# A change to a kernel

A Trainium2 kernel in raw Bass. Each change is traced through the code before it is run; then its result is given, and at the end why.

## The inputs

From the reference program:

~~~python
D_MODEL = 1024
BATCH = 1
SEQ = 256
DEPTH = 1
RW_HEAD_DIM = 64
RW_WIDTH = D_MODEL // 2
RW_HEADS = RW_WIDTH // RW_HEAD_DIM
RW_DECAY_RANK = 64
RW_ICLR_RANK = 64
RW_GATE_RANK = 128
RW_GN_EPS = 64e-5
RET_QK_DIM = 64
RET_QK_WIDTH = D_MODEL // 2
RET_HEADS = RET_QK_WIDTH // RET_QK_DIM
RET_V_DIM = 2 * RET_QK_DIM
RET_V_WIDTH = RET_HEADS * RET_V_DIM
RET_CHUNK = 128
ROPE_BASE = 10000.0
RET_GN_EPS = 1e-5
D_FF = 2816
CONV_WIDTH = 3
RMS_EPS = 1e-6
RW_SIZES = (RW_WIDTH, RW_WIDTH, RW_WIDTH, RW_DECAY_RANK, RW_ICLR_RANK, RW_GATE_RANK)
RET_SIZES = (RET_QK_WIDTH, RET_QK_WIDTH, RET_V_WIDTH, RET_V_WIDTH)
RW_COLS = sum(RW_SIZES)
RET_COLS = sum(RET_SIZES)
IN_SIZES = (RW_COLS, RET_COLS, D_MODEL, D_MODEL)
IN_COLS = sum(IN_SIZES)
DEPTH_2 = 2
N_A_LAYERS = DEPTH_2 // 2
N_B_LAYERS = DEPTH_2 - N_A_LAYERS
SSM_EXPAND = 2
D_INNER = SSM_EXPAND * D_MODEL
SSM_HEAD_DIM = 64
SSM_HEADS = D_INNER // SSM_HEAD_DIM
SSM_GROUPS = 4
SSM_HPG = SSM_HEADS // SSM_GROUPS
def setup_inputs(seed=0):
    out = dict(first_inputs(seed))
    for name, value in second_inputs(seed + 1).items():
        if name != "x":
            out[name + "_2"] = value
    return out
def setup_inputs(seed=0):
    import zlib
    import numpy as np
    out = dict(_drawn_inputs(seed))
    spreads = {}
    factors = {'rw_w2': 8.0,
     'rw_lnx_b': 8.0,
     'ffn_conv_b': 6.115,
     'ssm_conv_b_2': 3.968,
     'kv_norm_w_2': 8.0,
     'k_norm_w_2': 8.0,
     'attn_norm_w_2': 8.0,
     'q_norm_w_2': 8.0,
     'attn_sinks_2': 34.393,
     'ple_norm_w_2': 8.0}
    for name, (base, spread) in spreads.items():
        noise = np.random.default_rng([zlib.crc32(name.encode()), seed]).standard_normal(out[name].shape)
        drawn = base * np.exp(spread * noise) if base else spread * noise
        out[name] = jnp.asarray(drawn.astype(out[name].dtype))
    for name, factor in factors.items():
        out[name] = (out[name] * factor).astype(out[name].dtype)
    return out
~~~

## The kernel

This version passes the check below. Parts that the changes do not touch are left out, as marked.

~~~python
from contextlib import ExitStack
import numpy as np
import concourse.bass as bass
from concourse import mybir
F32 = mybir.dt.float32
F32R = mybir.dt.float32r
I32 = mybir.dt.int32
ALU = mybir.AluOpType
ACT = mybir.ActivationFunctionType
AX = mybir.AxisListType
P = 128
D = 1024
KT = D // P
T = 256
# ... lines 15 to 18 left out
    row, col = r[:, None], r[None, :]
# ... lines 20 to 27 left out
        same = (row >> (k + 1)) == (col >> (k + 1))
# ... lines 29 to 35 left out
    where, at = {}, 0
# ... lines 37 to 43 left out
    def turned(name, w, c0, cols, first=0):
# ... lines 45 to 60 left out
        for part, c0 in (("g", 0), ("v", 2816)):
# ... lines 62 to 90 left out
    at, out = 0, {}
    for place, n in QUARTERS.items():
# ... lines 93 to 110 left out
def build(nc, io, out, where, ncols):
    ctx = ExitStack()
    with ctx:
# ... lines 114 to 116 left out
        def sem(name):
            if name not in sems:
                sems[name] = ctx.enter_context(nc.semaphore(name))
            return sems[name]
# ... lines 121 to 127 left out
        lora = sb("lora", [P, 2, 512])
# ... lines 129 to 143 left out
        def ar(at, *shape, of=arena):
            n = int(np.prod(shape))
            v = of[:, at:at + n]
            if len(shape) == 2:
                v = v.rearrange("p (a b) -> p a b", a=shape[0])
            if len(shape) == 3:
                v = v.rearrange("p (a b c) -> p a b c", a=shape[0], b=shape[1])
            if len(shape) == 4:
                v = v.rearrange("p (a b c d) -> p a b c d", a=shape[0], b=shape[1], c=shape[2])
            return v
# ... lines 154 to 165 left out
        pr = ar(2048, 14, 257)
        ld, av, kn = ar(5648, 4, 256), ar(6672, 4, 256), ar(7696, 4, 256)
        qr, kr = ar(9232, 2, 512), ar(10256, 2, 512)
        cc, gT = ar(11280, 4, 256), ar(12304, 4, 256)
        zr = ar(13328, 4, 2, 256)
        bt, kt = ar(15376, 4, 2, P), ar(16400, 4, 2, P)
        vrow, yrow = ar(17424, 2, 512), ar(5648, 2, 512)
# ... lines 173 to 177 left out
        lor = ar(22032, 2, 256)
# ... lines 179 to 223 left out
        mean, var, rs8 = sm(8, 2, 32), sm(72, 2, 32), sm(136, 2, 32)
# ... lines 225 to 230 left out
        angn = sm(1160, 4, 32)
# ... lines 232 to 245 left out
        colat, at = {}, 0
# ... lines 247 to 251 left out
        def pc(name, j, r0=0):
            a = colat[(name, r0)] + j
            return cols[:, a:a + 1]
# ... lines 255 to 275 left out
        def tiles(ap, n):
# ... lines 277 to 283 left out
        def take(pe, key, bank):
            if uses[bank]:
                pe.wait_ge(psum_emptied[bank], uses[bank])
            uses[bank] += 1
            use_of[key] = (bank, uses[bank])
            return PS[bank]
        def fill(ins, key):
            ins.then_inc(psum_full[use_of[key][0]], 1)
        def full(eng, key):
            bank, n = use_of[key]
            eng.wait_ge(psum_full[bank], n)
            return PS[bank]
        def empty(ins, key):
            ins.then_inc(psum_emptied[use_of[key][0]], 1)
        def emptied(eng, *keys):
            for key in keys:
                bank, n = use_of[key]
                eng.wait_ge(psum_emptied[bank], n)
# ... lines 302 to 306 left out
        HEADS = [4 if n == 0 else 2 for n, _, _, _ in UNITS]
        block = ctx.enter_context(nc.Block())
        @block.tensor
        def _(pe):
            mm = pe.matmul
# ... lines 312 to 407 left out
            def column_turns(g):
                pe.wait_ge(sem(f"stage_landed{g}"), 16 * len(STAGES[g]))
                n = sum(p[2] for p in STAGES[g])
                turns(("cols", g), 4 + g % 4 if g else 0, [stage[0:n, g, :]])
# ... lines 412 to 415 left out
            def dense(place):
                for m in range(*quarters[place]):
                    name, (half, r) = DENSE[m // 8], divmod(m % 8, 4)
                    i, kk = divmod(r, 2)
                    key = lambda t: (name, t)
                    if half == kk == 0:
                        dense_banks[i] = take(pe, key(i), 6 + i)
                    w = unit(f"{name}.{half}")
                    for k in (2 * kk, 2 * kk + 1):
                        last = mm3(dense_banks[i][:, :], both(xT, every, 4 * half + k, slice(i * P, i * P + P)),
                                   both(w, every, k, every), half + k == 0, half == 1 and k == 3)
                    if half and kk:
# ... lines 428 to 436 stand in the diff
                if m == 0:
                    column_turns(1)
# ... lines 439 to 452 stand in the diff
                    ps = take(pe, ("ss",), 6)
                    for i in range(2):
                        for p in range(4):
                            last = mm(ps[:, 8 * i + 2 * p:8 * i + 2 * p + 2], ex[:, p, P * i:P * i + P],
                                      const("blk")[:, 0:P:64], start=True, stop=True)
# ... lines 458 to 464 stand in the diff
                        ps = take(pe, ("kn", q), 4 + q)
                        for e in range(2):
                            p = 2 * q + e
                            for i in range(2):
                                last = mm(ps[:, T * e + P * i:T * e + P * i + P],
                                          kwide[:, i, P * p:P * p + P], ident, start=True, stop=True)
                        fill(last, ("kn", q))
            dense("bonus")
            pe.wait_ge(sem("rk_ready"), 4)
            for q in range(2):
                ps = take(pe, ("bs", q), 4 + q)
# ... lines 476 to 480 left out
            for i in range(2):
                turns(("vT", i), 2 + i, [pr[:, 8 + p, 1 + P * i:1 + P * i + P] for p in range(4)])
            dense("decayed")
            pe.wait_ge(sem("decayed"), 1)
            for n in range(2):
                if n == 0:
                    turns(("kbT", 0), 2, [kt[:, p, 0, :] for p in range(4)])
                    turns(("kbT", 1), 3, [bt[:, p, 0, :] for p in range(4)])
                for hd in range(8):
                    p, o = hd // 2, hd % 2
                    r = slice(64 * o, 64 * o + 64)
# ... lines 492 to 503 stand in the diff
                    for q in range(2):
                        pe.wait_ge(sem("lk_ready"), 12 * n + 2 * (k - 1) + q + 1)
                        if k > 1:
                            emptied(pe, ("x", n, k - 1, q), ("xt", n, k - 1, q))
                        ps = take(pe, ("t1", n, k, q), 4 + q)
                        for e in range(4):
                            last = mm(ps[:, P * e:P * e + P], lk[:, 4 * q + e, :], inv[:, 4 * q + e, :],
                                      start=True, stop=True)
                        fill(last, ("t1", n, k, q))
                    dense(("t", n, k))
                    for q in range(2):
                        emptied(pe, ("t1", n, k, q))
                        for key, a, b, bank in ((("x", n, k, q), invT, t1, 2 * q), (("xt", n, k, q), t1, invT, 2 * q + 1)):
# ... lines 517 to 519 left out
                            for e in range(4):
                                hd = 4 * q + e
# ... lines 522 to 534 left out
                for p in range(4):
                    if n:
                        mm(ps[:, P * p:P * p + P], zr[:, p, n, 0:P], s0[:, p, :], start=True, stop=False)
                    for o in range(2):
                        hd = 2 * p + o
# ... lines 540 to 552 left out
                for p in range(4):
                    if n:
                        mm(ps[:, P * p:P * p + P], zr[:, p, n, P:2 * P], s0[:, p, :], start=True, stop=False)
                    for o in range(2):
                        hd = 2 * p + o
# ... lines 558 to 578 left out
            def outputs_of(n):
# ... lines 580 to 582 left out
                for g in range(2):
                    ps = take(pe, ("o", n, g), 4 + g)
                    for e in range(2):
# ... lines 586 to 588 left out
                        for o in range(2):
                            hd = 2 * p + o
# ... lines 591 to 610 left out
            pe.wait_ge(sem("y_rows"), 2)
# ... lines 612 to 687 left out
            def spread(z):
# ... lines 689 to 692 left out
                for e in range(4):
                    hd = 8 * g + 4 * hf + e
# ... lines 695 to 697 left out
            def diagonal(g, n):
                pe.wait_ge(sem("wT_ready"), 4 * g + 2 * n + 2)
                ps = take(pe, ("yd", g, n), 6 + n)
                for e in range(8):
                    hd = 8 * g + e
# ... lines 703 to 844 left out
            def scores(z):
# ... lines 846 to 930 left out
        def _(pool):
# ... lines 932 to 945 left out
            pool.dma_start(lora[0:64, 0, :], io["rw_w2"][0]).then_inc(sem("lora_landed"), 16)
            pool.dma_start(lora[64:128, 0, :], io["rw_a2"][0]).then_inc(sem("lora_landed"), 16)
            pool.dma_start(lora[:, 1, :], io["rw_g2"][0]).then_inc(sem("lora_landed"), 16)
            def spread_row(dst, src, s):
                pool.dma_start(dst, src.partition_broadcast(P)).then_inc(sem(s), 16)
# ... lines 951 to 979 left out
        def _(act):
            chain = [0]
            def link(ins):
                chain[0] += 1
                ins.then_inc(sem("act_chain"), 1)
                act.wait_ge(sem("act_chain"), chain[0])
# ... lines 986 to 1006 left out
            def root_table():
                A(sm(76, 1), eps6, ACT.Sqrt)
            xs_count = [0]
            def row_sums(n, i):
# ... lines 1011 to 1017 left out
                A(rstd[:, i:i + 1], ssq[:, i:i + 1], ACT.Sqrt, scale=1.0 / D, bias=eps6).then_inc(sem("root"), 1)
# ... lines 1019 to 1021 left out
            def post_sums(key, n, i):
# ... lines 1023 to 1026 left out
                A(halfsq[:, i:i + 1], ssq[:, z:z + 1], ACT.Identity, scale=1.0 / D, bias=eps6).then_inc(sem("post_half"), 1)
# ... lines 1028 to 1034 left out
            def post_norm(key, m, n):
                root_table()
# ... lines 1037 to 1039 left out
            def copy(dst, key, w=512, func=ACT.Copy, part_=P):
                ps = full(act, key)
                empty(A(dst, ps[0:part_, 0:w], func), key)
            act.wait_ge(sem("eps_set"), 1)
            A(rstd[:, 3:4], eps6, ACT.Sqrt)
            norm(0)
# ... lines 1046 to 1062 stand in the diff
                elif name[1] == "v":
                    f = int(name[2])
                    copy(vr[:, i, 512 * f:512 * f + 512], (name, i))
                elif name[1] == "g":
                    f = int(name[2])
                    copy(gr[:, i, 512 * f:512 * f + 512], (name, i), func=ACT.Silu)
                else:
                    f = int(name[2])
                    copy(sg[:, i, f // 2, 512 * (f % 2):512 * (f % 2) + 512], (name, i), func=ACT.Sigmoid)
            act.wait_ge(sem("keep_ready"), 1)
            for m, j in enumerate(RW):
                for c in (2 * j, 2 * j + 1):
                    ps = full(act, ("rw", c))
                    A(pr[:, c, 1:257], ps[:, 0:T], ACT.Identity, scale=keep[:, c:c + 1]).then_inc(sem("rw_kept"), 1)
                split_to(f"rw{j}", 2)
                if m == 1:
                    act.wait_ge(sem("shifted"), 2)
# ... lines 1080 to 1106 stand in the diff
                        full(act, ("kn", q))
                    A(ex3[:, :, :], cc[:, :, :], ACT.Exp, scale=K_DECAY).then_inc(sem("e_done"), 1)
                    full(act, ("ss",))
                    A(ex[:, :, :], ld[:, :, :], ACT.Exp, scale=K_DECAY).then_inc(sem("e_done"), 1)
# ... lines 1111 to 1116 left out
            dense("values")
            for i in range(2):
                copy(vrow[:, i, :], ("vT", i))
            dense("decayed")
# ... lines 1121 to 1127 stand in the diff
                    dense(("t", n, k))
                    dense(("x", n, k))
                    if n == 0 and k == 3:
                        act.wait_ge(sem("angles"), 1)
                        A(cosd[:, :, 0:32], angn[:, :, :], ACT.Sin).then_inc(sem("trig"), 1)
                        A(sind[:, :, 32:64], ang[:, :, :], ACT.Sin).then_inc(sem("trig"), 1)
                if n:
                    for dst, key in ((qT, "qT"), (kTr, "kTr")):
                        for i in range(2):
                            ps = full(act, (key, i))
                            empty(A(dst[:, :, P * i:P * i + P], ps[:, :].rearrange("p (a b) -> p a b", a=4), ACT.Copy),
                                  (key, i))
                copy(rhs[:], ("rhs", n))
                dense(("rhs", n))
                copy(sa[:], ("sa", n))
# ... lines 1143 to 1166 stand in the diff
                    dense_out(name, 0 if r == 6 else 1)
                if r in (4, 8):
                    split_to(f"{name}.{r // 4 - 1}", 2)
# ... lines 1170 to 1216 left out
            for c in range(24):
# ... lines 1218 to 1222 left out
                A(cacc[:, c % 4, :], ps[:, 0:T], ACT.Identity, bias=scb(c), scale=scw(3, c)).then_inc(sem("stap0"), 1)
# ... lines 1224 to 1230 left out
                if c == 15:
# ... lines 1232 to 1235 left out
                    A(adt[:, :, :], adt[:, :, :], ACT.Ln, bias=1.0).then_inc(sem("dt_log"), 1)
# ... lines 1237 to 1253 left out
            def group_squares(g, i):
                act.wait_ge(sem("yz_ready"), 2 * g + i + 1)
                A(xd[:, i, 512 * g:512 * g + 512], xs[:, i, 512 * g:512 * g + 512], ACT.Square,
                  accum_out=mean[:, i, g:g + 1]).then_inc(sem("yg_sq"), 1)
            def group_root(g):
                act.wait_ge(sem("yg_sq"), 2 * g + 2)
                A(var[:, :, g], mean[:, :, g], ACT.Sqrt, scale=1.0 / 512, bias=eps6).then_inc(sem("yg_root"), 1)
# ... lines 1261 to 1268 left out
            for z, (g, n, hf) in enumerate(STEPS):
# ... lines 1270 to 1272 left out
                for e in range(4):
                    hd = 8 * g + 4 * hf + e
# ... lines 1275 to 1301 left out
            def embed(m):
                n = 3 if m == 0 else 5
                before = "so7" if m == 0 else "ao3"
# ... lines 1305 to 1333 left out
            def head_squares(sq, key, width):
                ps = full(act, key)
                A(sq, ps[:, 0:width], ACT.Square).then_inc(sem("hn_sq"), 1)
            def head_root(count, heads_):
                act.wait_ge(sem("hn_in"), count)
                A(rs8[:, :, heads_], var[:, :, heads_], ACT.Sqrt).then_inc(sem("hn_root"), 1)
# ... lines 1340 to 1363 left out
            def exps(z):
                n, u, o, gh = UNITS[z]
                hd, w = 8 * u + 4 * o + 2 * gh, 512 // HEADS[z]
# ... lines 1367 to 1405 left out
        def _(ve):
            chain = [0]
            def link(ins):
                chain[0] += 1
                ins.then_inc(sem("ve_chain"), 1)
                ve.wait_ge(sem("ve_chain"), chain[0])
            TT, TS, STT = ve.tensor_tensor, ve.tensor_scalar, ve.scalar_tensor_tensor
            mul, add, sub, mx_ = ALU.mult, ALU.add, ALU.subtract, ALU.max
            def bc(a, *shape):
                return a.broadcast_to(list(shape))
# ... lines 1416 to 1433 left out
            def columns(g):
                m = sum(p[2] for p in STAGES[g])
                ps = full(ve, ("cols", g))
                empty(ve.tensor_copy(cols[:, STAGE_AT[g]:STAGE_AT[g] + m], ps[:, 0:m]), ("cols", g))
                emptied(ve, ("cols", g))
            def row_scale(n, i):
                ve.wait_ge(sem("root"), 2 * n + i + 1)
                link(ve.reciprocal(rstd[:, i:i + 1], rstd[:, i:i + 1]))
                TS(hs[:, i, :], h[:, i, :], rstd[:, i:i + 1], None, mul).then_inc(sem("rows_scaled"), 1)
            def scale(n, i, x, w, r0=0):
                for q in range(2):
# ... lines 1445 to 1448 left out
                    TT(four(hs[:, i, 512 * q:512 * q + 512]), four(ps), bc(g.unsqueeze(2), P, 4, P), mul)                         .then_inc(sem("xT_scaled"), 1)
            def lower_rows(n, i, x):
                for q in range(2):
# ... lines 1452 to 1454 left out
                    TT(x[1][c], four(hs[:, i, 512 * q:512 * q + 512]), x[0][c].bitcast(F32), sub)                         .then_inc(sem("xT2_lower_ready" if x is xT2 else "xT_lower_ready"), 1)
# ... lines 1456 to 1458 left out
            def post_rows(key, m, i):
# ... lines 1460 to 1470 left out
                STT(out=h[:, i, :], in0=tmph[:, i, :], scalar=rstd[:, 2 + i:3 + i], in1=h[:, i, :], op0=mul, op1=add)                     .then_inc(sem("h_ready"), 1)
# ... lines 1472 to 1497 left out
            dense_at = [0]
            def dense(place):
                before, after = quarters[place]
                until = max(before, after - 3)
                for m in range(dense_at[0] + 1, until + 1):
                    name, r = DENSE[(m - 1) // 8], (m - 1) % 8 + 1
                    if r in (4, 8):
                        split_to(f"{name}.{r // 4 - 1}", 2)
                dense_at[0] = max(dense_at[0], until)
            def angles():
                ve.wait_ge(sem("consts_landed"), 16)
                ve.wait_ge(sem("pos_landed"), 32)
                link(ve.tensor_copy(posf[:, :], posi[:, :]))
# ... lines 1511 to 1517 stand in the diff
                for piece in (c1, c2, two_pi - c1 - c2):
                    link(STT(out=ang[:, :, :], in0=angn[:, :, :], scalar=-piece, in1=ang[:, :, :], op0=mul, op1=add))
                link(TS(ang[:, :, :], ang[:, :, :], 3.1415925, -3.1415925, ALU.min, mx_))
                link(TS(angn[:, :, :], ang[:, :, :], float(np.pi / 2), None, add))
                link(TS(cosd[:, :, 32:64], angn[:, :, :], float(np.pi), -two_pi, ALU.is_gt, mul))
                link(TT(angn[:, :, :], angn[:, :, :], cosd[:, :, 32:64], add))
                TS(angn[:, :, :], angn[:, :, :], 3.1415925, -3.1415925, ALU.min, mx_).then_inc(sem("angles"), 1)
            def angle_rows():
                ve.wait_ge(sem("trig"), 2)
                link(ve.tensor_copy(cosd[:, :, 32:64], cosd[:, :, 0:32]))
                link(TS(sind[:, :, 0:32], sind[:, :, 32:64], -1.0, None, mul))
            for m, j in enumerate(RW):
                for c in ((13, 12) if m == 0 else (2 * j, 2 * j + 1)):
                    ps = full(ve, ("rw", c))
                    ve.wait_ge(sem("rw_kept"), 2 * m + 2)
                    ins = STT(out=pr[:, c, 2:257], in0=ps[:, 0:T - 1], scalar=pc("rw_mu", c), in1=pr[:, c, 2:257],
                              op0=mul, op1=add)
                    ins.then_inc(sem("shifted"), 1)
# ... lines 1536 to 1553 stand in the diff
                            ins = ve.tensor_tensor_scan(cc[:, p, c], bc(const("ones")[:, 0:1], P, P), ld[:, p, c], 0.0,
                                                        mul, add)
                            ins.then_inc(sem("scan"), 1)
                    ve.wait_ge(sem("knorm_root"), 1)
                    ve.reciprocal(kroot[:, :, :], kroot[:, :, :]).then_inc(sem("knorm_ready"), 1)
# ... lines 1559 to 1562 left out
                    link(TT(c4, c4, bc(mid.unsqueeze(2), P, 8, P), sub))
                    link(TT(ld[:, :, :], cc[:, :, :], ld[:, :, :], sub))
                    ve.nop().then_inc(sem("cum_ready"), 1)
                    TT(fcol[:, :], fcol[:, :], cc[:, :, 127], add).then_inc(sem("fcol_in"), 1)
# ... lines 1567 to 1585 left out
            TT(ld[:, :, :], kn[:, :, :], av[:, :, :], mul).then_inc(sem("kav"), 1)
# ... lines 1587 to 1597 left out
                if p % 2:
                    empty(ins, ("bs", p // 2))
            dense("decayed")
# ... lines 1601 to 1626 stand in the diff
                    ps = full(ve, ("m", n, hd))
                    if n and hd == 0:
                        full(ve, ("y", 0))
                    empty(TT(mats[:, hd, :, :].rearrange("p (a b) c -> p a (b c)", a=2),
                             ps[:, :].rearrange("p (a b) -> p a b", a=2), bc(both_masks.unsqueeze(1), P, 2, 2 * P), mul),
                          ("m", n, hd))
                emptied(ve, *[("m", n, hd) for hd in range(8)])
# ... lines 1634 to 1638 left out
                TT(invT[:, :, :], mats[:, :, 0, :], bc(const("off0").unsqueeze(1), P, 8, P), mul).then_inc(sem("inv_masked"), 1)
                emptied(ve, ("L", n, 0), ("L", n, 1))
                ve.wait_ge(sem("inv_masked"), n + 1)
                TT(inv[:, :, :], inv[:, :, :], bc(ident.unsqueeze(1), P, 8, P), add).then_inc(sem("inv_halves"), 1)
                ve.wait_ge(sem("inv_halves"), n + 1)
                TT(invT[:, :, :], invT[:, :, :], bc(ident.unsqueeze(1), P, 8, P), add).then_inc(sem("inv_start"), 1)
                dense(("L", n))
                ve.wait_ge(sem("inv_start"), n + 1)
                for k in range(1, LEVELS):
                    for q in range(2):
                        for key, dst in ((("x", n, k, q), inv), (("xt", n, k, q), invT)):
# ... lines 1650 to 1652 left out
                            ps = full(ve, key)
                            d = dst[:, 4 * q:4 * q + 4, :]
                            empty(TT(d, d, four(ps), add), key)
# ... lines 1656 to 1670 stand in the diff
                    emptied(ve, ("st",))
                    ve.wait_ge(sem("f_done"), 1)
                    for p in range(4):
                        ins = TS(s0[:, p, :], s0[:, p, :], fcol[:, p:p + 1], None, mul)
                        ins.then_inc(sem("s0c"), 1)
                    ve.wait_ge(sem("s0c"), 4)
# ... lines 1677 to 1700 stand in the diff
                TT(t1_, x, bc(cosd[:, tab, :].unsqueeze(1), P, n, 64), mul)
                TT(t2_[:, :, 0:32], x[:, :, 32:64], bc(sind[:, tab, 0:32].unsqueeze(1), P, n, 32), mul)
                return TT(t2_[:, :, 32:64], x[:, :, 0:32], bc(sind[:, tab, 32:64].unsqueeze(1), P, n, 32), mul)
            for g in range(2):
                ps = full(ve, ("R", g))
                empty(TT(rst[:, 2 * g:2 * g + 2, :], four(ps, 2), bc(const("blkret").unsqueeze(1), P, 2, 256), mul),
                      ("R", g))
            dense("R")
            for n in range(2):
                for o in range(2):
# ... lines 1711 to 1714 left out
                    for p in range(4):
                        hd = 2 * p + o
                        ins = STT(out=sT[:, hd, :], in0=ps[:, P * p:P * p + P], scalar=float(GAMMA[hd] ** -128.0),
# ... lines 1718 to 1737 stand in the diff
                    ins = TS(yrw[:, p, P * i:P * i + P], ps[:, P * p:P * p + P], pc("rw_lnx_w", p), pc("rw_lnx_b", p),
                             mul, add)
                empty(ins, ("yT", i))
            emptied(ve, ("yT", 0), ("yT", 1))
# ... lines 1742 to 1748 stand in the diff
            TT(yrwT[1][:, :, :], yrw[:, :, :], yrwT[0][:, :, :].bitcast(F32), sub).then_inc(sem("yrwT_ready"), 1)
            output_norm(1)
            for m in range(dense_at[0] + 1, 81):
# ... lines 1752 to 1768 left out
            def merge(i):
# ... lines 1770 to 1774 left out
                TT(mrow[:, i, :], mrow[:, i, :], mtmp.rearrange("p a b -> p (a b)"), add).then_inc(sem("merged"), 1)
# ... lines 1776 to 1825 left out
            TS(masks[:, 1, :], const("incl"), 1.0, 2.0 ** 100, sub, mul).then_inc(sem("mask_parts"), 1)
            TS(masks[:, 2, :], const("strict"), 1.0, 2.0 ** 100, sub, mul).then_inc(sem("mask_parts"), 1)
            TS(masks[:, 3, :], const("strict"), -(2.0 ** 100), None, mul).then_inc(sem("mask_parts"), 1)
# ... lines 1829 to 1839 left out
            def step_logs():
# ... lines 1841 to 1843 left out
                TT(adt[:, :, :], dtv[:, :, :], bc(arow.unsqueeze(1), P, 2, 32), mul).then_inc(sem("adt_ready"), 1)
# ... lines 1845 to 1875 left out
            def skip_rows(i):
                TT(hv(xs[:, i, :]), hv(xs[:, i, :]), bc(dsk_.unsqueeze(2), P, 32, 64), mul).then_inc(sem("skipped"), 1)
# ... lines 1878 to 1880 left out
            TT(hv(xdd[:]), hv(xd[:, 0, :]), bc(dte.unsqueeze(2), P, 32, 64), mul).then_inc(sem("xd_ready"), 1)
# ... lines 1882 to 1892 left out
            def weigh(z):
# ... lines 1894 to 1897 left out
                TT(wT[:, n, 4 * hf:4 * hf + 4, :], eT2[:, z % 2, :].rearrange("p (a b) -> p a b", a=4),
                   bc(cbm[:, n, P * g:P * g + P].unsqueeze(1), P, 4, P), mul).then_inc(sem("wT_ready"), 1)
# ... lines 1900 to 1927 left out
            def group_scale(g):
                ve.wait_ge(sem("yg_root"), g + 1)
                link(ve.reciprocal(var[:, :, g], var[:, :, g]))
                for i in range(2):
                    c = slice(512 * g, 512 * g + 512)
                    TS(xs[:, i, c], xs[:, i, c], var[:, i, g:g + 1], None, mul).then_inc(sem("yg_rows"), 1)
# ... lines 1934 to 1987 left out
            def embed(m):
                n = 3 if m == 0 else 5
                key, before = ("so", "so7") if m == 0 else ("fo", "ao3")
# ... lines 1991 to 2001 left out
                for f in range(2):
                    if f == 0:
                        split_to(f"pg{m}0.1")
                    for i in range(2):
# ... lines 2006 to 2012 left out
                        TT(h[:, i, c], h[:, i, c], tmph[:, i, c], add).then_inc(sem("out_ready") if m else sem("ple_joined"), 1)
# ... lines 2014 to 2035 left out
            def head_sums(sq, heads_, count, done, scale_):
# ... lines 2037 to 2040 left out
                TS(var[:, :, heads_], var[:, :, heads_], scale_ / 64, scale_ * 1e-6, mul, add).then_inc(sem("hn_in"), 1)
            def head_scales(heads_, count):
                ve.wait_ge(sem("hn_root"), count)
                link(ve.reciprocal(rs8[:, :, heads_], rs8[:, :, heads_]))
            def key_rows():
# ... lines 2046 to 2051 left out
                for i in range(2):
                    c = slice(512, 768)
                    link(rope_products(heads(kvr[:, i, 0:256], 4), 4, i, heads(at1[:, i, c], 4), heads(at2[:, i, c], 4)))
                    TT(akr[:, i, :], at1[:, i, c], at2[:, i, c], add).then_inc(sem("ak_tiles"), 1)
                ve.wait_ge(sem("ak_tiles"), 2)
                ve.nop().then_inc(sem("ak_rows"), 1)
            def query_rope(u, i):
# ... lines 2059 to 2064 left out
                dst = aqr[:, i, c].rearrange("p (g o d) -> p o g d", g=4, o=2)
                for o in range(2):
                    TT(dst[:, o, :, :], src[0][:, o, :, :], src[1][:, o, :, :], add).then_inc(sem("aq_parts"), 1)
# ... lines 2068 to 2085 left out
            def softmax_in(z):
                n, u, o, gh = UNITS[z]
                nh, w = (4, P) if n == 0 else (2, 2 * P)
                hd = 8 * u + 4 * o + 2 * gh
# ... lines 2090 to 2094 left out
                TT(dsk[:, z, 0:nh], sinks[:, hd:hd + nh], m, add).then_inc(sem("sub_ready"), 1)
            def softmax_out(z):
                n, u, o, gh = UNITS[z]
                nh = 4 if n == 0 else 2
                hd = 8 * u + 4 * o + 2 * gh
# ... lines 2100 to 2160 left out
~~~

## The check

Each version is built for the chip and then run in the instruction-level simulator with its race detector on. The run must end, and the outputs must be finite and agree with the reference within bounds. A version can fail by a data race, a semaphore race, a deadlock, NaN or inf, wrong values, a read of memory that it has not written, or a refusal by the build. The simulator fills memory that was never written with NaN and refuses most reads of bytes that still belong to an earlier tile. The race detector takes semaphore waits and drains, with what follows from them, as order. Queue order serves between TensorE's matmuls and transposes, except in the row-tile case below; on another engine it does not order a compute instruction's write after an earlier compute instruction's read, whatever the distance. It also counts as data races, when nothing orders them, two engines on one PSUM bank and 32-partition quadrant, reads included; two matmuls from different row tiles of one tiling mode into one bank and quadrant; and two Pool instructions in which different Q7 cores both read or both write the same 16 partitions, the cores being counted from each operand's start partition. A wait on an engine's compute instruction covers its earlier compute instructions. Most reads of SBUF or PSUM bytes last written under another tensor's name are refused, padding included.

## Change 1, to the kernel above

~~~diff
--- before.py
+++ after.py
@@ -428,9 +428,6 @@
                         fill(last, key(i))
                     if i and kk:
                         used(f"{name}.{half}", *((last,) if half == 0 else (None, key(1))))
-            def lora_product(name, p, bank, a, b):
-                ps = take(pe, (name, p), bank)
-                fill(mm(ps[:, 0:T], a, b, start=True, stop=True), (name, p))
             for m, j in enumerate(RW):
                 turned(f"rw{j}", [("rw", 2 * j), ("rw", 2 * j + 1)], (2 * (m % 2), 2 * (m % 2) + 1),
                        0 if m == 0 else None)
@@ -439,14 +436,18 @@
                 if m == 1:
                     column_turns(2)
                     column_turns(3)
+                    column_turns(4)
                 if m == 2:
-                    column_turns(4)
                     pe.wait_ge(sem("lora_landed"), 48)
                     pe.wait_ge(sem("lora_in"), 2)
-                    for p in range(4):
-                        c = slice(P * p, P * p + P)
-                        lora_product("w", p, 4 + p % 2, lora[0:64, 0, c], lor[0:64, 0, :])
-                        lora_product("a", p, 6 + p % 2, lora[64:128, 0, c], pr[64:128, 12, 1:257])
+                    for q in range(2):
+                        for name, bank, r, x in (("w", 4, slice(0, 64), lor[0:64, 0, :]),
+                                                 ("a", 6, slice(64, 128), pr[64:128, 12, 1:257])):
+                            ps = take(pe, (name, q), bank + q)
+                            for e in range(2):
+                                last = mm(ps[:, T * e:T * e + T], lora[r, 0, P * (2 * q + e):P * (2 * q + e) + P], x,
+                                          start=True, stop=True)
+                            fill(last, (name, q))
                 if m == 3:
                     pe.wait_ge(sem("consts_landed"), 16)
                     pe.wait_ge(sem("kk_squared"), 4)
@@ -458,7 +459,8 @@
                     fill(last, ("ss",))
                 if m == 4:
                     for p in range(4):
-                        lora_product("g", p, 6 + p % 2, lora[:, 1, P * p:P * p + P], lor[:, 1, :])
+                        ps = take(pe, ("g", p), 4 + p)
+                        fill(mm(ps[:, 0:T], lora[:, 1, P * p:P * p + P], lor[:, 1, :], start=True, stop=True), ("g", p))
                 if m == 5:
                     pe.wait_ge(sem("knorm_wide"), 1)
                     for q in range(2):
@@ -492,12 +494,13 @@
                     ps = take(pe, ("m", n, hd), hd % 4)
                     mm(ps[:, 0:256], bt[r, p, n, :], zr[r, p, n, :], start=True, stop=True)
                     fill(mm(ps[:, 256:512], kt[r, p, n, :], zr[r, p, n, :], start=True, stop=True), ("m", n, hd))
-                for o in range(2):
-                    r = slice(64 * o, 64 * o + 64)
-                    ps = take(pe, ("L", n, o), 4 + o)
-                    for p in range(4):
-                        last = mm(ps[:, P * p:P * p + P], zr[r, p, n, 0:P], bt[r, p, n, :], start=True, stop=True)
-                    fill(last, ("L", n, o))
+                    if hd in (3, 5):
+                        o = hd // 5
+                        r = slice(64 * o, 64 * o + 64)
+                        ps = take(pe, ("L", n, o), 4 + o)
+                        for p in range(4):
+                            last = mm(ps[:, P * p:P * p + P], zr[r, p, n, 0:P], bt[r, p, n, :], start=True, stop=True)
+                        fill(last, ("L", n, o))
                 dense(("L", n))
                 pe.wait_ge(sem("inv_start"), n + 1)
                 for k in range(1, LEVELS):
@@ -1046,17 +1049,17 @@
             split_to(f"rw{RW[0]}", -1)
             norm_upper(0)
             split_to(f"rw{RW[1]}")
-            dense_at = [0]
-            def dense(place, behind=3):
+            dense_at, outs_at = [0], [0]
+            def dense(place, behind=3, outs_behind=3):
                 before, after = quarters[place]
-                until = max(before, after - behind)
-                for m in range(dense_at[0] + 1, until + 1):
+                outs, until = max(before, after - min(behind, outs_behind)), max(before, after - behind)
+                for m in range(min(dense_at[0], outs_at[0]) + 1, outs + 1):
                     name, r = DENSE[(m - 1) // 8], (m - 1) % 8 + 1
-                    if r in (6, 8):
+                    if r in (6, 8) and m > outs_at[0]:
                         dense_out(name, 0 if r == 6 else 1)
-                    if r in (4, 8):
+                    if r in (4, 8) and dense_at[0] < m <= until:
                         split_to(f"{name}.{r // 4 - 1}", 2)
-                dense_at[0] = max(dense_at[0], until)
+                outs_at[0], dense_at[0] = max(outs_at[0], outs), max(dense_at[0], until)
             def dense_out(name, i):
                 if name in ("rq", "rk"):
                     copy((qr if name == "rq" else kr)[:, i, :], (name, i))
@@ -1080,27 +1083,29 @@
                     A(lor[:, 1, :], pr[:, 13, 1:257], ACT.Sigmoid).then_inc(sem("lora_in"), 1)
                     A(lor[0:64, 0, :], pr[0:64, 12, 1:257], ACT.Tanh).then_inc(sem("lora_in"), 1)
                 if m == 2:
+                    for q in range(2):
+                        for name, dst in (("w", ld), ("a", av)):
+                            ps = full(act, (name, q))
+                            for e in range(2):
+                                p = 2 * q + e
+                                ins = A(dst[:, p, :], ps[:, T * e:T * e + T], ACT.Sigmoid, bias=pc(f"rw_{name}0", p))
+                            empty(ins, (name, q))
                     for p in range(4):
                         act.wait_ge(sem("shifted"), 3 + p)
                         A(ex[:, p, :], pr[:, 4 + p, 1:257], ACT.Square, scale=pc("rw_k_k", p)).then_inc(sem("kk_squared"), 1)
-                    for p in range(4):
-                        ps = full(act, ("w", p))
-                        empty(A(ld[:, p, :], ps[:, 0:T], ACT.Sigmoid, bias=pc("rw_w0", p)), ("w", p))
-                        ps = full(act, ("a", p))
-                        empty(A(av[:, p, :], ps[:, 0:T], ACT.Sigmoid, bias=pc("rw_a0", p)), ("a", p))
                 if m == 3:
                     act.wait_ge(sem("knorm_in"), 1)
                     A(kroot[:, :, :], knorm[:, :, :], ACT.Sqrt).then_inc(sem("knorm_root"), 1)
-                    emptied(act, ("a", 0), ("a", 1), ("a", 2), ("a", 3))
+                    emptied(act, ("a", 0), ("a", 1))
                     for p in range(4):
                         A(ex2[:, p, :], av[:, p, :], ACT.Identity, scale=pc("rw_k_a", p), bias=om[:, p:p + 1]) \
                             .then_inc(sem("ka"), 1)
                 if m == 4:
+                    for p in range(4):
+                        copy(gT[:, p, :], ("g", p), T)
                     act.wait_ge(sem("knorm_ready"), 1)
                     A(kwide.rearrange("p i (a b) -> p i a b", a=8), kroot.unsqueeze(3).broadcast_to([P, 2, 8, 64]), ACT.Copy) \
                         .then_inc(sem("knorm_wide"), 1)
-                    for p in range(4):
-                        copy(gT[:, p, :], ("g", p), T)
                 if m == 6:
                     act.wait_ge(sem("cum_ready"), 1)
                     for q in range(2):
@@ -1121,7 +1126,7 @@
             copy(krow[:], ("kbT", 0))
             copy(brow[:], ("kbT", 1))
             for n in range(2):
-                dense(("L", n))
+                dense(("L", n), outs_behind=0)
                 for k in range(1, LEVELS):
                     for q in range(2):
                         copy(t1[:, 4 * q:4 * q + 4, :], ("t1", n, k, q))
@@ -1143,24 +1148,25 @@
                 dense(("sa", n))
                 copy(yrow[:, n, :], ("y", n))
                 dense(("y", n))
+            def norm_root(count, i, m, c0=0):
+                act.wait_ge(sem("gn_var"), count)
+                A(rs8[:, i:m, c0:c0 + 8], var[:, i:m, c0:c0 + 8], ACT.Sqrt).then_inc(sem("gn_root"), 1)
             dense("R")
-            dense(("scores", 0))
+            dense(("scores", 0), 0)
             for n in range(2):
                 for g in range(2):
                     copy(orow[:, n, 512 * g:512 * g + 512], ("o", n, g))
                 if n == 0:
                     dense(("scores", 1))
-            def norm_root(count, i, m):
-                act.wait_ge(sem("gn_var"), count)
-                A(rs8[:, i:m, 0:8], var[:, i:m, 0:8], ACT.Sqrt).then_inc(sem("gn_root"), 1)
-            norm_root(1, 0, 2)
+                    root_table()
+                    norm_root(2, 0, 2, 8)
+            norm_root(3, 0, 1)
             dense("o")
             dense("yT", 0)
-            norm_root(2, 0, 1)
             dense("end")
             act.wait_ge(sem("yrw_ready"), 1)
             A(yrwT[0][:, :, :], yrw[:, :, :], ACT.Copy).then_inc(sem("yrwT_upper"), 1)
-            norm_root(3, 1, 2)
+            norm_root(4, 1, 2)
             for m in range(dense_at[0] + 1, 81):
                 name, r = DENSE[(m - 1) // 8], (m - 1) % 8 + 1
                 if r in (6, 8):
@@ -1511,7 +1517,9 @@
                 link(TT(ang[:, :, :], bc(posf[:, :].unsqueeze(2), P, 4, 32), bc(const("inv").unsqueeze(1), P, 4, 32), mul))
                 magic = 1.5 * 2.0 ** 23
                 link(TS(angn[:, :, :], ang[:, :, :], 1.0 / (2 * np.pi), magic, mul, add))
-                link(TS(angn[:, :, :], angn[:, :, :], magic, None, sub))
+                TS(angn[:, :, :], angn[:, :, :], magic, None, sub).then_inc(sem("turns_counted"), 1)
+            def angles_left():
+                ve.wait_ge(sem("turns_counted"), 1)
                 two_pi = 2 * np.pi
                 c1 = float(np.float32(6.28125))
                 c2 = float((two_pi - c1) // 2.0 ** -19 * 2.0 ** -19)
@@ -1536,18 +1544,17 @@
                 for c in (2 * j, 2 * j + 1):
                     ve.wait_ge(sem("shifted"), 2 * m + 2)
                     empty(ve.nop(), ("rw", c))
-                if m == 2:
-                    columns(4)
                 split_to(f"rw{j}", 2)
                 if m == 1:
                     columns(2)
                     columns(3)
+                    columns(4)
                 if m == 3:
                     ps = full(ve, ("ss",))
                     empty(TS(knorm[:, :, :], ps[:, 0:16].rearrange("p (a b) -> p a b", a=2), 1e-24, None, mx_), ("ss",))
                     emptied(ve, ("ss",))
                     ve.nop().then_inc(sem("knorm_in"), 1)
-                    emptied(ve, ("w", 0), ("w", 1), ("w", 2), ("w", 3))
+                    emptied(ve, ("w", 0), ("w", 1))
                     for p in range(4):
                         for n in range(2):
                             c = slice(P * n, P * n + P)
@@ -1601,26 +1608,43 @@
             incl = const("incl")
             both_masks = consts[:, where["strict"][0]:where["strict"][0] + 2 * P]
             h8 = lambda a, n=8: a[:, :, :].rearrange("p i (a b) -> p i a b", a=n)
-            def rope_tile(x, n, tab, t1_, t2_, dst):
+            def rope_tile(x, n, tab, t1_, t2_, dst, joined):
                 c = bc(cosd[:, tab, :].unsqueeze(1), P, n, 64)
                 s1 = bc(sind[:, tab, 0:32].unsqueeze(1), P, n, 32)
                 s2 = bc(sind[:, tab, 32:64].unsqueeze(1), P, n, 32)
-                TT(t1_, x, c, mul)
-                TT(t2_[:, :, 0:32], x[:, :, 32:64], s1, mul)
-                link(TT(t2_[:, :, 32:64], x[:, :, 0:32], s2, mul))
-                link(TT(dst, t1_, t2_, add))
-            def rope_piece(z):
+                if not joined:
+                    TT(t1_, x, c, mul)
+                    TT(t2_[:, :, 0:32], x[:, :, 32:64], s1, mul)
+                    TT(t2_[:, :, 32:64], x[:, :, 0:32], s2, mul).then_inc(sem("rope_parts"), 1)
+                else:
+                    link(TT(dst, t1_, t2_, add))
+            def rope_piece(z, joined):
                 x, g = ((qr, "gq"), (kr, "gk"))[z // 2]
                 i = z % 2
                 emptied(ve, ("rq", i), ("rk", i))
                 t = [ro[:, m, :].rearrange("p (a b) -> p a b", a=8) for m in range(2)]
                 v = h8(x)[:, i, :, :]
-                rope_tile(v, 8, i, t[0], t[1], v)
+                if joined:
+                    ve.wait_ge(sem("rope_parts"), z + 1)
+                rope_tile(v, 8, i, t[0], t[1], v, joined)
+                if not joined:
+                    return
                 ins = TT(v, v, bc(const(g).unsqueeze(2), P, 8, 64), mul)
                 if z % 2:
                     ins.then_inc(sem("qk_rope"), 1)
                 else:
                     link(ins)
+            def centre(x, sq, i, w, eps, c0=0):
+                c = slice(c0, c0 + 8)
+                link(ve.tensor_reduce(mean[:, i, c], x, AX.X, add))
+                link(TS(mean[:, i, c], mean[:, i, c], 1.0 / w, None, mul))
+                link(TT(x, x, bc(mean[:, i, c].unsqueeze(2), P, 8, w), sub))
+                link(TT(sq, x, x, mul))
+                link(ve.tensor_reduce(var[:, i, c], sq, AX.X, add))
+                TS(var[:, i, c], var[:, i, c], 1.0 / w, eps, mul, add).then_inc(sem("gn_var"), 1)
+            def centre_recurrent(i):
+                emptied(ve, ("y", i))
+                centre(yrow[:, i, :].rearrange("p (a b) -> p a b", a=8), ar(512 * i, 8, 64), i, 64, 64e-5, 8)
             ve.wait_ge(sem("decayed"), 1)
             for n in range(2):
                 for hd in range(8):
@@ -1656,15 +1680,21 @@
                         if k < LEVELS - 1:
                             emptied(ve, ("x", n, k, q))
                         emptied(ve, ("xt", n, k, q))
+                    if n and 1 < k < 6:
+                        rope_piece(k - 2, True)
                     dense(("t", n, k))
                     if n and k < 5:
-                        rope_piece(k - 1)
+                        rope_piece(k - 1, False)
                     dense(("x", n, k))
                     if n == 0 and k == 1:
                         angles()
+                    if n == 0 and k == 2:
+                        angles_left()
                     if n == 0 and k == 4:
                         angle_rows()
                 dense(("rhs", n))
+                if n:
+                    centre_recurrent(0)
                 if n == 0:
                     ps = full(ve, ("st",))
                     empty(TT(s0[:, :, :], four(ps), bc(const("blk").unsqueeze(1), P, 4, P), mul), ("st",))
@@ -1677,24 +1707,6 @@
                     ve.nop().then_inc(sem("state_ready"), 1)
                 dense(("sa", n))
                 dense(("y", n))
-            def centre(x, sq, tiles, n, w, eps, count):
-                for i in tiles:
-                    ins = ve.tensor_reduce(mean[:, i, 0:n], x[:, i, :, :], AX.X, add)
-                link(ins)
-                both_ = slice(tiles[0], tiles[-1] + 1)
-                link(TS(mean[:, both_, 0:n], mean[:, both_, 0:n], 1.0 / w, None, mul))
-                for i in tiles:
-                    ins = TT(x[:, i, :, :], x[:, i, :, :], bc(mean[:, i, 0:n].unsqueeze(2), P, n, w), sub)
-                link(ins)
-                for i in tiles:
-                    ins = TT(sq[:, i, :, :], x[:, i, :, :], x[:, i, :, :], mul)
-                link(ins)
-                for i in tiles:
-                    ins = ve.tensor_reduce(var[:, i, 0:n], sq[:, i, :, :], AX.X, add)
-                link(ins)
-                TS(var[:, both_, 0:n], var[:, both_, 0:n], 1.0 / w, eps, mul, add).then_inc(sem("gn_var"), 1)
-                ve.wait_ge(sem("gn_root"), count)
-                link(ve.reciprocal(rs8[:, both_, 0:n], rs8[:, both_, 0:n]))
             def by_head(a, w):
                 return a[:, :, 0:8 * w].rearrange("p i (a b) -> p i a b", a=8)
             def rope_products(x, n, tab, t1_, t2_):
@@ -1718,20 +1730,25 @@
                                   in1=incl, op0=mul, op1=mul)
                     empty(ins, ("s", n, o))
                 dense(("scores", n))
-            emptied(ve, ("y", 0), ("y", 1))
+                if n == 0:
+                    centre_recurrent(1)
             x = by_head(yrow, 64)
-            centre(x, by_head(ar(19472, 2, 512), 64), (0, 1), 8, 64, 64e-5, 1)
+            ve.wait_ge(sem("gn_root"), 1)
+            link(ve.reciprocal(rs8[:, :, 8:16], rs8[:, :, 8:16]))
             for i in range(2):
-                TT(x[:, i, :, :], x[:, i, :, :], bc(rs8[:, i, 0:8].unsqueeze(2), P, 8, 64), mul).then_inc(sem("y_rows"), 1)
-            dense("o")
+                TT(x[:, i, :, :], x[:, i, :, :], bc(rs8[:, i, 8:16].unsqueeze(2), P, 8, 64), mul).then_inc(sem("y_rows"), 1)
             def output_norm(i):
                 emptied(ve, ("o", i, 0), ("o", i, 1))
                 x = by_head(orow, P)
-                centre(x, by_head(ar(19472, 2, D), P), (i,), 8, P, 1e-5, 2 + i)
+                centre(x[:, i, :, :], ar(19472 + D * i, 8, P), i, P, 1e-5)
+                ve.wait_ge(sem("gn_root"), 2 + i)
+                link(ve.reciprocal(rs8[:, i, 0:8], rs8[:, i, 0:8]))
                 link(TT(x[:, i, :, :], x[:, i, :, :], bc(rs8[:, i, 0:8].unsqueeze(2), P, 8, P), mul))
                 for f in range(2):
                     emptied(ve, (f"rg{f}", i))
                 TT(orow[:, i, :], orow[:, i, :], gr[:, i, :], mul).then_inc(sem("o_rows"), 1)
+            output_norm(0)
+            dense("o")
             for i in range(2):
                 ps = full(ve, ("yT", i))
                 for p in range(4):
@@ -1742,7 +1759,6 @@
             link(TT(yrw[:, :, :], yrw[:, :, :], v_, add))
             TT(yrw[:, :, :], yrw[:, :, :], gT[:, :, :], mul).then_inc(sem("yrw_ready"), 1)
             split_to("rs1.1", 2)
-            output_norm(0)
             dense("yT")
             dense("end")
             ve.wait_ge(sem("yrwT_upper"), 1)
~~~

### Trace

1. The hunks in diff order.
- PE LoRA: `lora_product` goes. `("w",q)` takes banks 4, 5 and `("a",q)` takes 6, 7, two 256-column products each. `column_turns(4)` moves to m == 1.
- PE m == 4: `("g",p)` takes banks 4 to 7.
- PE chunk: `("L",n,o)` moves behind hd 3 and hd 5, banks 4 and 5.
- ACT `dense`: separate `outs_at`, `dense_at`; new `outs_behind`.
- ACT m == 2 to 4: `ld`, `av` sigmoids before the squares; `gT` before `kwide`.
- ACT tail: outputs at L without lag, `("scores",0)` with behind 0, `norm_root` reordered with `root_table()`, counts 2, 3, 4.
- DVE: `angles` split by `turns_counted`; `columns(4)` moves; waits on `("w",0..1)`.
- DVE: rope in two parts with `rope_parts`; new `centre`, using columns 8:16 of `mean`, `var`, `rs8` and scratch `ar(512*i, 8, 64)`; `output_norm(0)` moved before `dense("o")`.

2. LoRA banks. q=0 gives w in 4 and a in 6; q=1 gives w in 5 and a in 7. Products cover columns 0:256 and 256:512, so 512 fp32 fill exactly one bank. A second `start=True` clears bits but not data (the Trainium skill, PSUM page), and neither product accumulates further. Both products of a bank use one row tile: partitions 0:64 for w, 64:128 for a. The weight columns are 0, 128, 256, 384. One `fill` on the last product suffices because matmuls complete in program order (the Trainium skill, TensorE page).

3. Do ACT's sigmoids still follow the write of `pc("rw_w0", p)`? They used to come after waits up to `shifted` 6; now ACT has waited on only `shifted` 2. PE's `take(pe, ("w",0), 4)` waits for the last use of bank 4, which is `("cols",4)`: `4 + g % 4` is 4. That count comes from DVE's `tensor_copy` in `columns(4)`, behind columns 2 and 3. ACT's `full(act, ("w",0))` follows the matmul. Every printed group of columns is therefore ordered first, by that chain.

4. Moved column group. PE issues turns 2, 3, 4 at m == 1 on banks 6, 7, 4; DVE reads them in the same order at m == 1. The issuer of the stage 4 DMA is left out. Nothing printed makes it depend on m == 2.

5. Counts on banks 4 to 7 afterwards. DVE waits for `("w",0)`, `("w",1)`, whose empties sit on the second sigmoid of each pair, so all four `ld` slices are covered. ACT waits for `("a",0)`, `("a",1)` before reading `av`. Could g's empty on bank 4 meet the DVE wait for w instead? `take(pe, ("g",0), 4)` waits for w's empty, so g's is always the later increment. `("g",2)` needs ss emptied on bank 6, which DVE does at m == 3. `("kn",q)` then needs g 0 and 1 emptied; ACT does those copies before it waits for `knorm_ready`. No cycle: DVE's `knorm_ready` needs w and `knorm_root`, both from before ACT's m == 4.

6. `gT` loses the `knorm_ready` wait before its write. Its range is 12304 to 13328; `cc` ends at 12304 and `zr` starts at 13328, so no printed live buffer overlaps. An earlier tenant would be in a left-out line.

7. L. hd 3 gives o = 3//5 = 0, hd 5 gives o = 1. `p`, `o`, `r` are overwritten, but the loop sets them again at each hd, and m's `fill` has been issued. m uses banks 0 to 3, L uses 4 and 5, and all four products of an L use one row tile. The take waits for earlier readers. For n = 1 the last tenants of 4 and 5 are partly left out; the printed copies that empty n = 0's products precede ACT's and DVE's n = 1 work. DVE reads m first and L afterwards, so L only fills earlier.

8. ACT `dense`. Take before = 10, after = 14, `outs_behind=0` as an example: outs = 14, until = 11. Outputs at 14 (r = 6) are copied once, and `outs_at` becomes 14 while `dense_at` is 11. At the next place before = 14, so until is at least 14; the loop starts at 12, `m > outs_at[0]` skips 14's output, and the split at 12 is made. At the tail, could `range(dense_at[0] + 1, 81)` repeat an output? `dense("end")` uses 3 and 3 and its before is yT's after, so both counters agree. No output is repeated.

9. Can ACT's wait for an output at L stall PE through a missing split? An output may be awaited up to three quarters past `until`, the bound on the splits. `split_to(..., 2)` runs at least two units ahead, and each unit is four quarters, so PE already has the unit it needs. PE's `dense(("L", n))` also comes before its wait on `inv_start`. This closes as far as the printed lines reach; the body of `split_to` is left out.

10. Angles. `turns_counted` rises once, on the subtraction in k = 1; `angles_left` waits for 1 at k = 2. `two_pi`, `c1`, `c2` are defined in the second function, where they are used. ACT waits for `angles` only at k == 3 and DVE waits for `trig` at k == 4. The order holds.

11. Rope. Unjoined z = 0 to 3 runs at k = 1 to 4; joined z = 0 to 3 at k = 2 to 5. At k = 2, join 0 precedes products 1. The joined sum is linked, so `ro` has been read before products 1 overwrite it. `rope_parts` is 1, 2, 3, 4, matching z+1, and its increment is on the third product, so it covers the earlier two. `qk_rope` still totals 2, the last at k = 5. PE's wait on it is left out; ACT's copies of qT and kTr follow the level loop.

12. Norm counts. `gn_var`: recurrent tile 0 gives 1, tile 1 gives 2, `output_norm(0)` 3, `output_norm(1)` 4. ACT waits for 2, 3, 4. `gn_root` becomes 1, 2, 3, and DVE waits for 1, then 2 + i. The column slices match: `c0=8` for recurrence, 0 for output.

13. Does `root_table()` damage statistics? It writes `sm(76, 1)`; `var` starts at 72, so this is `var[:,0,4]`. The recurrent variance occupies 80:88 and 112:120, untouched. `output_norm(0)` writes 72:80 only after `ve.wait_ge(sem("gn_root"), 1)`, whose increment is behind `root_table` on ACT. Write and rewrite are ordered.

14. Scratch and data. `centre` links every dependent operation except its last, which carries `gn_var`. `yrow[:,0]` is centred in chunk 1 after `emptied(ve, ("y",0))`, while ACT's y 1 write goes to 6160:6672, which is disjoint. Arena columns 0:1024 hold the squares; printed `pr` begins at 2048, and who else occupies them is in left-out lines. `ar(19472, 8, P)` ends at 20496, the same range the old recurrent squares used at that point.

15. Can moving `output_norm(0)` before `dense("o")` deadlock? DVE needs ACT's `gn_root` 2, which follows the copies of `("o",1,g)`, and rg outputs for tile 0. PE's outputs need scores already made by DVE. The old `split_to("rs1.1", 2)` sits beside yT; if DENSE runs q, k, v, g, s, rg1's tile 0 is quarter 46 against 64 there, so DVE's earlier splits would cover it. DENSE itself is left out. ACT waits for `gn_var` 2 after `scores` 1, while DVE supplies it after `scores` 0: no cycle.

16. Weighing. No fault is established. The riskiest new access is the early sigmoid bias read, closed by PE's take of bank 4 behind `("cols",4)`; next comes `root_table` on `var`, closed by the `gn_root` 1 wait. What remains is the unseen occupancy of arena 0:1024 and the dense schedule around rg. The forecast is a pass.

Verdict before the run: it passes the check (chance of passing: 80 in 100).

### Result

The version passed the check.

## Why change 1 passed

A near version failed with a data race:

~~~text
PsumBankConflict: PSUM bank conflict (core 0): PE WRITE(bank4) and the earlier PE WRITE(bank4) both use PSUM bank 4, partitions 0-31, and nothing orders them: the earlier instruction is PE instruction #166 and engine PE is only synchronized with PE instructions through #117. PSUM collision: two Tensor Engine matmuls from different row tiles (stationary operands at SBUF partitions 0 and 64, tiling mode 64x128) write the same PSUM bank quadrant (partitions 0-127 and 0-127) without ordering. The PE array runs different row tiles of one tiling mode concurrently; on trn2 this is NRT error 1004 (PSUM_COLLISION) at 4 or more fp32 columns per matmul and silently wrong sums at 1-2 columns.
[cut]
~~~

From that version to this one (the hunks that bear on the fault; 3 others are left out):

~~~diff
--- before.py
+++ after.py
@@ -441,9 +441,12 @@
                     pe.wait_ge(sem("lora_landed"), 48)
                     pe.wait_ge(sem("lora_in"), 2)
-                    for p in range(4):
-                        c = slice(P * p, P * p + P)
-                        ps = take(pe, ("wa", p), 4 + p)
-                        mm(ps[:, 0:T], lora[0:64, 0, c], lor[0:64, 0, :], start=True, stop=True)
-                        fill(mm(ps[:, T:2 * T], lora[64:128, 0, c], pr[64:128, 12, 1:257], start=True, stop=True), ("wa", p))
+                    for q in range(2):
+                        for name, bank, r, x in (("w", 4, slice(0, 64), lor[0:64, 0, :]),
+                                                 ("a", 6, slice(64, 128), pr[64:128, 12, 1:257])):
+                            ps = take(pe, (name, q), bank + q)
+                            for e in range(2):
+                                last = mm(ps[:, T * e:T * e + T], lora[r, 0, P * (2 * q + e):P * (2 * q + e) + P], x,
+                                          start=True, stop=True)
+                            fill(last, (name, q))
                 if m == 3:
                     pe.wait_ge(sem("consts_landed"), 16)
~~~

The place most easily broken is the packing of the LoRA products two to a PSUM bank. The `w` operands start at partition 0 (`lora[0:64, 0, ...]`) and the `a` operands at partition 64 (`slice(64, 128)`), so they are different row tiles. The tuple `(("w", 4, slice(0, 64), ...), ("a", 6, slice(64, 128), ...))` with `take(pe, (name, q), bank + q)` puts `w` only in banks 4 and 5 and `a` only in 6 and 7. Both products in a bank therefore share a row tile, and queue order serves.

The near version took one bank, `4 + p`, for both: `mm(ps[:, 0:T], lora[0:64, ...])` and then `mm(ps[:, T:2 * T], lora[64:128, ...])`, with no wait between. Its message names bank 4, stationary operands at partitions 0 and 64, and mode 64x128. That is likely the pair for p = 0. Disjoint columns do not help.

The rule is in the check and the message, and the Trainium skill's PSUM page agrees: two row tiles of one tiling mode must not write one bank and quadrant unordered. The kernel before the change was protected by banks `4 + p % 2` and `6 + p % 2`. The moved `("L", n, o)` obeys it too: bank `4 + o` holds one `r` only, and `take` waits for the bank to be emptied.

On a chip. No chip run of this version is shown, and a pass in the simulator leaves that open.

The trace in hindsight. The forecast was right. Step 2 decided it: it set partitions 0:64 against 64:128, gave them separate banks, and found one row tile per bank. Step 7 applied the same test to L. Steps 4, 6, 9, 14 and 15 rested partly on left-out lines: the issuer of the stage 4 DMA, earlier tenants of `gT` and of arena columns 0:1024, the body of `split_to`, and the order of `DENSE`. The pass settles these doubts for the simulator's check only. Step 16 ranked the bias read and `root_table()` as riskiest and did not name the row-tile split, though step 2 had closed it.

To carry over. When matmuls of one tiling mode are packed into a shared PSUM bank and quadrant, compare the start partitions of their stationary operands: group products of one row tile per bank, or order them with a wait or an explicit drain, since disjoint columns and TensorE queue order do not protect different row tiles of one tiling mode.
